# A change to a kernel

A Trainium2 kernel in raw Bass. Each change is traced through the code before it is run; then its result is given, and at the end why.

## The inputs

From the reference program:

~~~python
D_MODEL = 1024
BATCH = 1
SEQ = 256
DEPTH = 1
DEC_BATCH = 8
DEC_SEQ = 1
PAST_LEN = 2048
PAGE_SIZE = 128
HEAD_DIM = 64
N_HEADS = D_MODEL // HEAD_DIM
H_SB = N_HEADS // 2
H_DIL = N_HEADS - H_SB
D_SB = H_SB * HEAD_DIM
D_DIL = H_DIL * HEAD_DIM
ROT_DIM = HEAD_DIM // 4
ROPE_THETA = 500000.0
DILATED_PATTERNS = ((128, 1), (512, 4), (2048, 16))
WIN_MAX = max(w for w, _ in DILATED_PATTERNS)
Q_BLOCK = 128
SB_BIAS_INIT = -6.0
PEER_HEADS = 8
PEER_N_KEYS = 128
PEER_N_EXPERTS = PEER_N_KEYS * PEER_N_KEYS
PEER_D_KEY = 256
PEER_TOPK = 16
TOK_BLOCK = 128
NORM_EPS = 1e-6
kernel_name = "hymba_stickbreak_dilated_peer_step"
_drawn_inputs = setup_inputs
def setup_inputs(seed: int = 0) -> dict:
    key = jax.random.key(seed)
    ks = jax.random.split(key, 24)
    n_pages = PAST_LEN // PAGE_SIZE
    n_used = DEC_BATCH * n_pages
    n_phys = n_used + max(1, n_used // 4)
    buf = min(WIN_MAX, PAST_LEN)
    d_in = 3 * D_SB + 3 * D_DIL
    def nrm(k, shape, scale=1.0):
        return scale * jax.random.normal(k, shape, jnp.float32)
    page_table = jax.random.permutation(ks[0], n_phys)[:n_used].reshape(DEC_BATCH, n_pages).astype(jnp.int32)
    return {
        "x_prompt": nrm(ks[1], (BATCH, SEQ, D_MODEL)),
        "x_sample": nrm(ks[2], (DEC_BATCH, DEC_SEQ, D_MODEL)),
        "cache_sb_k": nrm(ks[3], (DEPTH, n_phys, PAGE_SIZE, H_SB, HEAD_DIM)),
        "cache_sb_v": nrm(ks[4], (DEPTH, n_phys, PAGE_SIZE, H_SB, HEAD_DIM)),
        "cache_dil_k": nrm(ks[5], (DEPTH, DEC_BATCH, buf, H_DIL, HEAD_DIM)),
        "cache_dil_v": nrm(ks[6], (DEPTH, DEC_BATCH, buf, H_DIL, HEAD_DIM)),
        "page_table": page_table,
        "c_prompt": nrm(ks[7], (BATCH, D_MODEL)),
        "c_sample": nrm(ks[8], (DEC_BATCH, D_MODEL)),
        "w_ada": nrm(ks[9], (DEPTH, D_MODEL, 6 * D_MODEL), 0.5 * D_MODEL ** -0.5),
        "b_ada": nrm(ks[10], (DEPTH, 6 * D_MODEL), 0.02),
        "norm_mix": 1.0 + nrm(ks[11], (DEPTH, D_MODEL), 0.02),
        "w_in": nrm(ks[12], (DEPTH, D_MODEL, d_in), D_MODEL ** -0.5),
        "sb_bias": SB_BIAS_INIT + nrm(ks[22], (DEPTH, H_SB), 0.1),
        "norm_out_sb": 1.0 + nrm(ks[13], (DEPTH, D_SB), 0.02),
        "norm_out_dil": 1.0 + nrm(ks[14], (DEPTH, D_DIL), 0.02),
        "w_out": nrm(ks[15], (DEPTH, D_MODEL, D_MODEL), D_MODEL ** -0.5),
        "norm_ffn": 1.0 + nrm(ks[16], (DEPTH, D_MODEL), 0.02),
        "w_peer_q": nrm(ks[17], (DEPTH, D_MODEL, PEER_HEADS * PEER_D_KEY), D_MODEL ** -0.5),
        "peer_sub_keys": nrm(ks[18], (DEPTH, PEER_HEADS, 2, PEER_N_KEYS, PEER_D_KEY // 2), (PEER_D_KEY // 2) ** -0.5),
        "peer_u": nrm(ks[19], (DEPTH, PEER_N_EXPERTS, D_MODEL), D_MODEL ** -0.5),
        "peer_v": nrm(ks[20], (DEPTH, PEER_N_EXPERTS, D_MODEL), PEER_HEADS ** -0.5),
        "norm_final": 1.0 + nrm(ks[21], (D_MODEL,), 0.02),
    }
def setup_inputs(seed=0):
    import zlib
    import numpy as np
    out = dict(_drawn_inputs(seed))
    spreads = {}
    factors = {'norm_mix': 2.949,
     'norm_out_sb': 8.0,
     'norm_out_dil': 8.0,
     'norm_ffn': 7.263,
     'norm_final': 2.753}
    for name, (base, spread) in spreads.items():
        noise = np.random.default_rng([zlib.crc32(name.encode()), seed]).standard_normal(out[name].shape)
        drawn = base * np.exp(spread * noise) if base else spread * noise
        out[name] = __import__('jax').numpy.asarray(drawn.astype(out[name].dtype))
    for name, factor in factors.items():
        out[name] = (out[name] * factor).astype(out[name].dtype)
    return out
~~~

## The kernel

This version passes the check below. Parts that the changes do not touch are left out, as marked.

~~~python
from contextlib import ExitStack
import numpy as np
import concourse.bass as bass
from concourse import mybir
F32 = mybir.dt.float32
I32 = mybir.dt.int32
U32 = mybir.dt.uint32
ALU = mybir.AluOpType
ACT = mybir.ActivationFunctionType
AX = mybir.AxisListType.X
P = 128
D = 1024
KC = D // P
SEQ = 256
NB = 8
NTOK = SEQ + NB
HD = 64
NH = 8
DG = NH * HD
NPG = 16
PAST = NPG * P
WC = 256
WSLOTS = 4
ADA_CH, QKV_CH, OUT_CH, PQ_CH = 6 * D // WC, 6 * DG // WC, D // WC, 2 * D // WC
QA, KA, VA, QB_, KB_, VB_ = (DG * n for n in range(6))
KVP = 2
KVS = 4
CPB = NPG // KVP
TOPK = 16
NKEY = 128
NSLOT = 8
DIL_ROWS = 96
UNITS = 2 * NH + 1
PAIRS = NB * NH
SHIFT1, SCALE1 = 2, 3
GATE1, SHIFT2, SCALE2, GATE2 = range(4)
EPS = 1e-6
SCALE = HD ** -0.5
LOWEST = -3.0e38
MASKED = -1.0e30
_CONST = {}
_at = 0
for _name, _n in (("ident", P), ("tri", P), ("ones", P), ("later", P), ("cnt", 384), ("dbias", 384),
                  ("scnt", 384), ("sbias", 384), ("rope", 48), ("hmask", DG), ("unit8", 64), ("rep8", 64), ("fold8", NB), ("iota", TOPK)):
    _CONST[_name] = (_at, _n)
    _at += _n
NCONST = _at
def constants():
    c = np.zeros((P, NCONST), np.float32)
    def put(name, a):
        at, n = _CONST[name]
        c[:a.shape[0], at:at + n] = a.reshape(a.shape[0], n)
    p, f = np.arange(P)[:, None], np.arange(P)[None, :]
    put("ident", (p == f).astype(np.float32))
    put("tri", (p >= f).astype(np.float32))
    put("ones", np.ones((P, P), np.float32))
    put("later", (p < f).astype(np.float32))
    def count(d):
        d = np.asarray(d)
        return sum(((d >= 0) & (d <= w) & (d % s == 0)).astype(np.float32) for w, s in ((128, 1), (512, 4), (2048, 16)))
    cnt = np.concatenate([count(p - f), count(P + p - f), count(p - f)], 1)
    put("cnt", cnt)
    put("dbias", np.where(cnt > 0, 0.0, MASKED).astype(np.float32))
    far = np.full(P, -1)
    mid, long = far.copy(), far.copy()
    mid[:DIL_ROWS] = 512 - 4 * np.arange(DIL_ROWS)
    mid[DIL_ROWS] = 0
    long[:DIL_ROWS] = 2048 - 16 * np.arange(DIL_ROWS)
    scnt = np.tile(count(np.concatenate([P - np.arange(P), mid, long])), (NB * NH, 1))
    put("scnt", scnt)
    put("sbias", np.where(scnt > 0, 0.0, MASKED).astype(np.float32))
    inv = np.float32(500000.0) ** (-np.arange(8, dtype=np.float32) / np.float32(8))
    pos = np.concatenate([np.arange(SEQ), np.full(P, PAST)]).astype(np.float32)
    ang = (pos[:, None] * inv[None, :]).astype(np.float32)
    rope = np.concatenate([np.cos(ang), np.sin(ang)], 1).reshape(3, P, 16).transpose(1, 0, 2)
    put("rope", np.ascontiguousarray(rope).astype(np.float32))
    put("hmask", (np.arange(NH)[:, None] == (np.arange(DG) // HD)[None, :]).astype(np.float32))
    put("unit8", np.tile(np.eye(8, dtype=np.float32).reshape(1, 64), (P, 1)))
    put("rep8", np.tile(np.eye(NB, dtype=np.float32), (1, NH)))
    put("fold8", np.tile(np.eye(NB, dtype=np.float32), (NH, 1)))
    put("iota", np.tile(np.arange(TOPK, dtype=np.float32), (P, 1)))
    return c
class Count:
    def __init__(self, sem, base=0):
        self.sem, self.base, self.n = sem, base, 0
    def inc(self, instruction):
        instruction.then_inc(self.sem, 1)
        self.n += 1
    def value(self):
        return self.base + self.n
    def wait(self, eng):
        eng.wait_ge(self.sem, self.value())
def build(nc, A):
    ctx = ExitStack()
    with ctx:
        def sb(name, shape, dt=F32):
            return ctx.enter_context(nc.sbuf_tensor(name, shape, dt))
        def sem(name):
            return ctx.enter_context(nc.semaphore(name))
        const = sb("const", [P, NCONST])
        def cst(name):
            at, n = _CONST[name]
            return const[:, at:at + n]
# ... lines 104 to 107 left out
        H = sb("H", [P, 3, D])
        HT = sb("HT", [P, KC * NTOK])
        QKV = sb("QKV", [P, 3, 6 * DG])
        R = sb("R", [P, NSLOT, 2 * D])
        Z = sb("Z", [P, 3, NPG * NB * NH])
# ... lines 113 to 124 left out
        selst = sb("selst", [NH, 2, NB])
        msk = sb("msk", [NH, DG])
        gall = sb("gall", [P, UNITS, TOPK])
        idx = sb("idx", [P, UNITS, TOPK], I32)
        idst = sb("idst", [P, 2, TOPK], I32)
        gst = sb("gst", [P, TOPK])
        dots = sb("dots", [P, TOPK])
        gel = sb("gel", [P, TOPK])
        wgt = sb("wgt", [P, TOPK])
        diag = sb("diag", [P, 4, P])
        hT = HT[:, :].rearrange("p (c n) -> p c n", c=KC)
        Rf = R[:, :, :].rearrange("p s n -> p (s n)")
        W = [R[:, s, :].rearrange("p (c n) -> p c n", c=KC) for s in range(WSLOTS)]
        KV = [Rf[:, WSLOTS * 2048 + s * 1024:WSLOTS * 2048 + (s + 1) * 1024].rearrange("p (g n) -> p g n", g=KVP)
              for s in range(KVS)]
        m_flat = m_all[:, :, :].rearrange("p s n -> p (s n)")
        DK = [m_flat[:, s * 3 * DG:(s + 1) * 3 * DG].rearrange("p (g n) -> p g n", g=3) for s in range(2)]
        subk = R[:, WSLOTS, :].rearrange("p (g n) -> p g n", g=16)
        QB = Rf[:, 6 * 2048:8 * 2048].rearrange("p (b n) -> p b n", b=NB)
        z4 = Z[:, 0, :].rearrange("p (g b h) -> p g b h", g=NPG, b=NB)
        z1, zt, zl = Z[:, 0, :], Z[:, 1, :], Z[:, 2, :]
        cwork = [Z[0:9, n, :] for n in range(3)]
        Hf = H[:, :, :].rearrange("p t n -> p (t n)")
        aw = [Hf[:, n * 768:(n + 1) * 768].rearrange("p (j n) -> p j n", j=2) for n in range(3)]
        stq = Hf[:, 2304:2560].rearrange("p (t n) -> p t n", t=2)
        stk = Hf[:, 2560:2816].rearrange("p (t n) -> p t n", t=2)
        qk = HT[:, 0:512]
        pT = HT[:, 512:1280].rearrange("p (j n) -> p j n", j=2)
        Qf = QKV[:, :, :].rearrange("p t n -> p (t n)")
        S = Qf[:, 0:UNITS * 2 * NKEY].rearrange("p (i c n) -> p i c n", i=UNITS, c=2)
        tw = Qf[:, 6144:9216]
        eq = Z[:, 0, 0:2 * 512].rearrange("p (j n) -> p j n", j=2)
        eqz = Z[:, 1, :]
        sc, rep, cand, crep, oh, oh2 = (tw[:, n * 256:(n + 1) * 256] for n in range(6))
        tsm = tw[:, 1536:2048]
        tv = [tsm[:, 0:16], tsm[:, 16:32]]
        tif = [tsm[:, 32:48], tsm[:, 48:64]]
        cv, ctop_d, ctop_e = tsm[:, 64:80], tsm[:, 80:96], tsm[:, 96:112]
        eidf, row_f, col_f, e1f, e2f = (tsm[:, 112 + 16 * n:128 + 16 * n] for n in range(5))
        tst = tsm[:, 200:204]
        tiu = [sb("tiu0", [P, TOPK], U32), sb("tiu1", [P, TOPK], U32)]
        ciu = sb("ciu", [P, TOPK], U32)
        cint = sb("cint", [P, 2, TOPK], U32)
        ps = ctx.enter_context(nc.psum_tensor("ps", [P, 8, 512], F32))
        names = """c_in x_in small_in w_used sel_ready ada_mm ada_ev bc_mm bc_ev cs_ready cT_mm cT_ev m1_ready
          h_ssq h_rt h_ready hT_mm hT_ev qkv_ev qb_mm qb_ev k_used rot_done new_out kv_out z_l z_abs z_suf
          z_s z_e zz_a dk_used qd_mm qd_ev dT_mm dm_ready de_ready dp_ready dU_mm pd_ev st_ready t_mm t_ev
          sc_mm s_l s_t s_L s_mm s_a s_e s_am o_mm o_ev d_zm d_e d_p d_tr d_pT d_o d_oe ast_ready v_used
          msk_ready oA_mm vd_used pdst_ready mskd_ready oB_mm mg_ready mg_mm mg_ev out_ev m2_ready bc2_mm
          bc2_ev pq_mm pq_ev score_mm score_ev top_done id_st g_st dot_done gel_done w_done diag_done
          e_used ff_ready f_rt y_ready y_out hr_mm hr_ev copied dve act
          kst dst sbs dis tks subk_in z_v topsm tope fin_in""".split()
        s = {n: sem(n) for n in names}
        w_ready = [sem(f"w_ready{n}") for n in range(WSLOTS)]
        k_ready = [sem(f"k_ready{n}") for n in range(KVS)]
        v_ready = [sem(f"v_ready{n}") for n in range(KVS)]
        dk_ready = [sem(f"dk_ready{n}") for n in range(2)]
        dv_ready = [sem(f"dv_ready{n}") for n in range(2)]
        e_ready = [sem(f"e_ready{n}") for n in range(NSLOT)]
        TP = [P, P, NB]
        DILS = ((0, P, bass.ds(PAST - P, P)), (1, DIL_ROWS, bass.ds(PAST - 512, DIL_ROWS, step=4)),
                (2, DIL_ROWS, bass.ds(0, DIL_ROWS, step=16)))
        block = ctx.enter_context(nc.Block())
        wait_value = {eng: eng.alloc_register("wait_value") for eng in (nc.vector, nc.tensor, nc.gpsimd)}
        def wait_apart(eng, semaphore, value):
            if not isinstance(value, int):
                eng.reg_mov(wait_value[eng], value)
                value = wait_value[eng]
            eng.wait_ge(s["c_in"], 64)
            eng.wait_ge(semaphore, value)
        @block.sync
        def _(sp):
            sp.dma_start(const[:, :], A["consts"]).then_inc(s["c_in"], 16)
            sp.dma_start(cwork[0], A["c9"]).then_inc(s["c_in"], 16)
            sp.dma_start(cwork[2], A["norm_mix"].to_broadcast([9, D])).then_inc(s["c_in"], 16)
            sp.dma_start(b24[:, :], A["b_ada"]).then_inc(s["c_in"], 16)
            for t in range(3):
                sp.dma_start(x[0:TP[t], t, :], A["x"][t * P:t * P + TP[t], :]).then_inc(s["x_in"], 16)
            sp.dma_start(nffn[:, :], A["norm_ffn"].to_broadcast([9, D])).then_inc(s["small_in"], 16)
            sp.dma_start(sbb[:, :], A["sb_bias"].to_broadcast([P, NH])).then_inc(s["small_in"], 16)
            sp.dma_start(gcol[:, :], A["g_out"]).then_inc(s["small_in"], 16)
            sp.dma_start(pages[:, :], A["pages"]).then_inc(s["small_in"], 16)
            sp.wait_ge(s["small_in"], 64)
            def page_chunk(b, c, cache, ready, waits):
                for sm, v in waits:
                    sp.wait_ge(sm, v)
                for g in range(KVP):
                    page = sp.value_load(pages[0:1, bass.ds(b * NPG + c * KVP + g, 1)], min_val=0, max_val=159)
                    sp.dma_start(KV[c % KVS][:, g, :],
                                 cache[bass.ds(page, 1)].rearrange("a p n -> (a p) n")).then_inc(ready[c % KVS], 16)
            def copy_window(b):
                for src, dst in ((A["dil_k"], A["dil_k_s"]), (A["dil_v"], A["dil_v_s"])):
                    n = (PAST - 1) * DG // 4
                    for q in range(4):
                        sp.dma_start(dst[bass.ds(b, 1), bass.ds(q * n, n)].rearrange("a (r n) -> (a r) n", r=P),
                                     src[bass.ds(b, 1), bass.ds(DG + q * n, n)].rearrange("a (r n) -> (a r) n", r=P)
                                     ).then_inc(s["copied"], 16)
            for c in range(CPB):
                page_chunk(0, c, A["sb_k"], k_ready, [(s["k_used"], c - KVS + 1)] if c >= KVS else [])
                if c == KVS - 1:
                    with sp.Fori(0, 2) as i:
                        copy_window(i)
            with sp.Fori(1, NB) as b:
                for c in range(CPB):
                    page_chunk(b, c, A["sb_k"], k_ready, [(s["k_used"], b * CPB + (c - KVS + 1))])
            sp.wait_ge(s["rot_done"], 1)
            sp.dma_start(A["dil_k_s"][:, (PAST - 1) * DG:], QKV[0:NB, 2, KB_:KB_ + DG]).then_inc(s["new_out"], 16)
            sp.dma_start(A["dil_v_s"][:, (PAST - 1) * DG:], QKV[0:NB, 2, VB_:VB_ + DG]).then_inc(s["new_out"], 16)
            for name, col in (("sb_k", KA), ("sb_v", VA), ("dil_k", KB_), ("dil_v", VB_)):
                for t in range(2):
                    sp.dma_start(A[name + "_p"][t * P:(t + 1) * P, :], QKV[:, t, col:col + DG]).then_inc(s["kv_out"], 16)
            for name, col in (("sb_k_n", KA), ("sb_v_n", VA)):
                sp.dma_start(A[name], QKV[0:NB, 2, col:col + DG]).then_inc(s["kv_out"], 16)
            sp.wait_ge(s["new_out"], 32)
            sp.wait_ge(s["h_ready"], 3)
            def window_keys(b, slot, src, new, ready, waits):
                for sm, v in waits:
                    sp.wait_ge(sm, v)
                rows = src[bass.ds(b, 1), :].rearrange("a (r n) -> (a r) n", n=DG)
                for g, n, sel in DILS:
                    sp.dma_start(DK[slot][0:n, g, :], rows[sel, :]).then_inc(ready[slot], 16)
                sp.dma_start(DK[slot][DIL_ROWS:DIL_ROWS + 1, 1, :],
                             new[bass.ds(b, 1), (PAST - 1) * DG:]).then_inc(ready[slot], 16)
            def value_pages(b, first=False):
                for c in range(CPB):
                    page_chunk(b, c, A["sb_v"], v_ready,
                               [] if first and c < KVS else [(s["v_used"], b * CPB + (c - KVS + 1))])
            for b in range(2):
                window_keys(b, b, A["dil_k"], A["dil_k_s"], dk_ready, [])
            sp.wait_ge(s["k_used"], NB * CPB)
            value_pages(0, first=True)
            with sp.Fori(1, NB // 2) as i:
                for j in range(2):
                    window_keys(i * 2 + j, j, A["dil_k"], A["dil_k_s"], dk_ready, [(s["dk_used"], i * 2 + (j - 1))])
                    value_pages(i * 2 + (j - 1))
            value_pages(NB - 1)
            for b in range(2):
                window_keys(b, b, A["dil_v"], A["dil_v_s"], dv_ready, [(s["dk_used"], NB)])
            with sp.Fori(1, NB // 2) as i:
                for j in range(2):
                    window_keys(i * 2 + j, j, A["dil_v"], A["dil_v_s"], dv_ready, [(s["vd_used"], i * 2 + (j - 1))])
            with sp.Fori(2, NB) as i:
                copy_window(i)
            sp.wait_ge(s["vd_used"], NB)
            sp.dma_start(subk, A["subk"].rearrange("p (g n) -> p g n", g=16)).then_inc(s["subk_in"], 16)
            sp.wait_ge(s["h_ready"], 6)
            sp.dma_start(m_all[:, SHIFT2, :], A["norm_final"].to_broadcast([P, D])).then_inc(s["fin_in"], 16)
            for n, (t, dst) in enumerate(((0, A["y_p"][0:P, :]), (1, A["y_p"][P:SEQ, :]), (2, A["y_s"]))):
                sp.wait_ge(s["y_ready"], n + 1)
                sp.dma_start(dst, H[0:TP[t], t, :]).then_inc(s["y_out"], 16)
            sp.wait_ge(s["kv_out"], 16 * 10)
            sp.wait_ge(s["copied"], 16 * 8 * NB)
            sp.wait_ge(s["y_out"], 48)
        @block.gpsimd
        def _(pool):
            rounds = (ADA_CH + QKV_CH + OUT_CH + PQ_CH) // WSLOTS
            for k in range(WSLOTS):
                pool.dma_start(R[:, k, :], A["wts"][k]).then_inc(w_ready[k], 16)
            with pool.Fori(1, rounds) as r:
                for k in range(WSLOTS):
                    pool.wait_ge(s["w_used"], r * WSLOTS + (k - WSLOTS + 1))
                    pool.dma_start(R[:, k, :], A["wts"][bass.ds(r * WSLOTS + k, 1)].rearrange("a p n -> (a p) n")
                                   ).then_inc(w_ready[k], 16)
            def head_rows(i, par, first):
                pool.wait_ge(s["top_done"], i + 1)
                pool.tensor_copy(idst[:, par, :], idx[:, bass.ds(i, 1), :].rearrange("p a n -> p (a n)")
                                 ).then_inc(s["id_st"], 1)
                wait_apart(pool, s["id_st"], i + 1)
                for k in range(TOPK):
                    if not (first and k < NSLOT):
                        wait_apart(pool, s["e_used"], i * TOPK + (k - NSLOT + 1))
                    pool.indirect_dma_start(
                        out=R[:, k % NSLOT, :], out_offset=None, in_=A["uv"],
                        in_offset=bass.IndirectOffsetOnAxis(ap=idst[:, par, k:k + 1], axis=0),
                    ).then_inc(e_ready[k % NSLOT], 16)
            head_rows(0, 0, True)
            head_rows(1, 1, False)
            with pool.Fori(1, NH) as i:
                head_rows(i * 2, 0, False)
                head_rows(i * 2 + 1, 1, False)
            pool.wait_ge(s["top_done"], UNITS)
            pool.tensor_copy(idst[:, 0, :], idx[:, UNITS - 1, :]).then_inc(s["id_st"], 1)
            pool.wait_ge(s["id_st"], UNITS)
            for k in range(TOPK):
                pool.wait_ge(s["e_used"], (UNITS - 1) * TOPK + (k - NSLOT + 1))
                pool.indirect_dma_start(
                    out=R[0:PAIRS, k % NSLOT, :], out_offset=None, in_=A["uv"],
                    in_offset=bass.IndirectOffsetOnAxis(ap=idst[0:PAIRS, 0, k:k + 1], axis=0),
                ).then_inc(e_ready[k % NSLOT], 16)
        @block.tensor
        def _(pe):
            def w_round(r, k):
                pe.wait_ge(w_ready[k], r * 16 + 16)
            pe.wait_ge(s["c_in"], 64)
            pe.wait_ge(s["cs_ready"], 1)
            for c in range(KC):
                last = pe.transpose(ps[:, 7, c * 9:(c + 1) * 9], cwork[0][:, c * P:(c + 1) * P], ident[0:9, 0:9])
            last.then_inc(s["cT_mm"], 1)
            pe.wait_ge(s["cT_ev"], 1)
            def ada_chunk(r, first, sel, k, bank):
                w_round(r + first, k)
                pe.wait_ge(s["sel_ready"], (r + sel) * WSLOTS + (k + 1))
                out = ps[0:9, bank + k % 2, 0:WC]
                for c in range(KC):
                    last = pe.matmul(out, cT[:, c, :], W[k][:, c, :], start=(c == 0), stop=False)
                last.then_inc(s["w_used"], 1)
                pe.matmul(out, bsel[:, k % 2, :], b24[:, :], start=False, stop=True).then_inc(s["ada_mm"], 1)
            def spread_rows(order, ready, value, mm, ev):
                pe.wait_ge(ready, value)
                n = 0
                for slot in order:
                    for h in range(2):
                        if n >= 4:
                            pe.wait_ge(ev, n - 3)
                        pe.matmul(ps[:, 4 + n % 4, :], ident[0:9, 8:9].to_broadcast([9, P]),
                                  m_rows[:, slot, h * 512:(h + 1) * 512], start=True, stop=True).then_inc(mm, 1)
                        n += 1
# ... lines 342 to 355 left out
            def project(base, r, k, ev, wait_ev):
                w_round(base // WSLOTS + r, k)
                if wait_ev is not None:
                    pe.wait_ge(ev, wait_ev)
                for t in range(3):
                    out = ps[0:TP[t], 2 * (k % 2) + t // 2, (t % 2) * WC:(t % 2 + 1) * WC]
                    for c in range(KC):
                        last = pe.matmul(out, hT[:, c, t * P:t * P + TP[t]], W[k][:, c, :],
                                         start=(c == 0), stop=(c == KC - 1))
                    if t == 2:
                        last.then_inc(s["w_used"], 1)
            with pe.Fori(0, 2) as r:
                for k in range(WSLOTS):
                    ada_chunk(r, 0, 0, k, 0)
# ... lines 370 to 376 left out
            for b in range(NB):
                if b >= 4:
                    pe.wait_ge(s["qb_ev"], b - 3)
                pe.matmul(ps[:, 4 + b % 4, :], ident[0:NB, b:b + 1].to_broadcast([NB, P]), QKV[0:NB, 2, QA:QA + DG],
                          start=True, stop=True).then_inc(s["qb_mm"], 1)
            with pe.Fori(1, QKV_CH // WSLOTS) as r:
                for k in range(WSLOTS):
                    project(base, r, k, s["qkv_ev"], r * WSLOTS + (k - 1))
            pe.wait_ge(s["qkv_ev"], QKV_CH)
            def turn_pair(i):
                pe.wait_ge(s["st_ready"], i + 1)
                for n, st in enumerate((stq, stk)):
                    for t in range(2):
                        last = pe.transpose(ps[:, 0, (2 * n + t) * P:(2 * n + t + 1) * P], st[:, t, :], ident)
                last.then_inc(s["t_mm"], 1)
                pe.wait_ge(s["t_ev"], i + 1)
            with pe.Fori(0, NH // 2) as g:
# ... lines 394 to 402 left out
                for j in range(2):
                    L = aw[1][:, j, :]
# ... lines 405 to 419 left out
                pe.wait_ge(s["o_ev"], g + 1)
            pe.wait_ge(s["k_used"], NB * CPB)
            pe.wait_ge(s["ada_ev"], ADA_CH)
            for b in range(NB):
# ... lines 424 to 435 left out
            def add_row(bank, j, first):
                return pe.matmul(ps[0:NB, bank, :], selst[:, j, :], msk[:, :], start=first, stop=True,
                                 skip_group_check=True)
            def pages_pv(i, j):
                pe.wait_ge(s["ast_ready"], i + 1)
                for c in range(CPB):
                    pe.wait_ge(v_ready[c % KVS], (i * 2 + (c // KVS + 1)) * 32)
                    for g in range(KVP):
                        last = pe.matmul(ps[0:NH, 6 + j, :], ast[:, j, c * KVP + g, :], KV[c % KVS][:, g, :],
                                         start=(c + g == 0), stop=(c * KVP + g == NPG - 1))
                    last.then_inc(s["v_used"], 1)
            def pages_row(i, j, first=False):
                wait_apart(pe, s["msk_ready"], i + 1)
                add_row(3, j, first).then_inc(s["oA_mm"], 1)
# ... lines 450 to 474 left out
            dilated_pair(0, first=True)
            with pe.Fori(1, NH // 2) as g:
                dilated_pair(g)
            pe.wait_ge(s["dk_used"], NB)
# ... lines 479 to 486 left out
            def window_pv(i, j, value):
                pe.wait_ge(s["pdst_ready"], i + 1)
                pe.wait_ge(dv_ready[j], value)
                for g, n in ((0, P), (1, DIL_ROWS + 1), (2, DIL_ROWS)):
                    last = pe.matmul(ps[0:NH, 6 + j, :], ast[0:n, j, g, :], DK[j][0:n, g, :],
                                     start=(g == 0), stop=(g == 2))
                last.then_inc(s["vd_used"], 1)
            def window_row(i, j, first=False):
                wait_apart(pe, s["mskd_ready"], i + 1)
                add_row(4, j, first).then_inc(s["oB_mm"], 1)
            window_pv(0, 0, 64)
            window_pv(1, 1, 64)
            window_row(0, 0, first=True)
            with pe.Fori(1, NB // 2) as i:
                window_pv(i * 2, 0, i * 64 + 64)
                window_row(i * 2 - 1, 1)
# ... lines 503 to 513 left out
            pe.wait_ge(s["hT_ev"], 10)
            pe.wait_ge(s["subk_in"], 16)
            base = ADA_CH + QKV_CH + OUT_CH
            def query_group(r, k, j, first):
                m = r * 8 + (2 * k + j)
                if j == 0:
                    w_round(base // WSLOTS + r, k)
                if not (first and 2 * k + j < 2):
                    pe.wait_ge(s["pq_ev"], m - 1)
                for c in range(KC):
                    last = pe.matmul(ps[:, j, 0:NTOK], W[k][:, c, j * P:(j + 1) * P], hT[:, c, :],
                                     start=(c == 0), stop=(c == KC - 1))
                last.then_inc(s["w_used"] if j else s["pq_mm"], 1)
            def score_group(r, k, j, first):
                m = r * 8 + (2 * k + j)
                pe.wait_ge(s["pq_ev"], m + 1)
                if not (first and 2 * k + j < 2):
                    pe.wait_ge(s["score_ev"], m - 1)
                for t in range(2):
                    last = pe.matmul(ps[:, 2 + j, t * P:(t + 1) * P], eq[:, j, t * P:(t + 1) * P],
                                     subk[:, bass.ds(m, 1), :].rearrange("p a n -> p (a n)"), start=True, stop=True)
                last.then_inc(s["score_mm"], 1)
            def pq_round(r, first):
                for k in range(WSLOTS):
                    for j in range(2):
                        query_group(r, k, j, first)
                    for j in range(2):
                        score_group(r, k, j, first)
            pq_round(0, True)
            with pe.Fori(1, 2) as r:
                pq_round(r, False)
            pe.wait_ge(s["pq_ev"], 16)
            for j in range(2):
                for h in range(NH):
                    m = 2 * h + j
                    last = pe.matmul(ps[0:PAIRS, 0, j * NKEY:(j + 1) * NKEY], eqz[:, m * PAIRS:(m + 1) * PAIRS],
                                     subk[:, m, :], start=(h == 0), stop=(h == NH - 1))
            last.then_inc(s["score_mm"], 1)
            for q in range(2):
                last = pe.matmul(ps[0:PAIRS, 6 + q, :], cst("rep8")[0:NB, :], H[0:NB, 2, q * 512:(q + 1) * 512],
                                 start=True, stop=True)
            last.then_inc(s["hr_mm"], 1)
            pe.wait_ge(s["hr_ev"], 1)
            pe.wait_ge(s["score_ev"], 17)
            def experts(t, banks):
                for q in range(2):
                    pe.matmul(ps[:, banks + q, :], zeroP, H[:, t, q * 512:(q + 1) * 512], start=True, stop=False,
                              skip_group_check=True)
                with pe.Fori(0, NH) as h:
                    for k in range(TOPK):
                        pe.wait_ge(s["diag_done"], h * TOPK + (t * 128 + k + 1))
                        for q in range(2):
                            last = pe.matmul(ps[:, banks + q, :], diag[:, k % 4, :],
                                             R[:, k % NSLOT, D + q * 512:D + (q + 1) * 512],
                                             start=False, stop=False, skip_group_check=True)
                        last.then_inc(s["e_used"], 1)
            zeroP = tw[:, 2048:2048 + P]
            pe.wait_ge(s["z_v"], 1)
            experts(0, 4)
            experts(1, 6)
            for k in range(TOPK):
                pe.wait_ge(s["diag_done"], (UNITS - 1) * TOPK + k + 1)
                for q in range(2):
                    last = pe.matmul(ps[0:NB, q, :], diag[0:PAIRS, k % 4, 0:NB],
                                     R[0:PAIRS, k % NSLOT, D + q * 512:D + (q + 1) * 512],
                                     start=(k == 0), stop=(k == TOPK - 1))
                last.then_inc(s["e_used"], 1)
        @block.scalar
        def _(act):
# ... lines 583 to 587 left out
            def stage_sel(a, k):
                act.activation(bsel[:, k % 2, :], ident[0:ADA_CH, bass.ds(a, 1)].to_broadcast([ADA_CH, 9]), ACT.Copy
                               ).then_inc(s["sel_ready"], 1)
            def ada_ev(r, sel, k, slot, bank):
                a = (r + sel) * WSLOTS + k
                act.wait_ge(s["ada_mm"], a + 1)
                act.activation(m_rows[:, bass.ds(slot, 1), k * WC:(k + 1) * WC].rearrange("p a n -> p (a n)"),
                               ps[0:9, bank + k % 2, 0:WC], ACT.Copy).then_inc(s["ada_ev"], 1)
                stage_sel(a + 2, k)
            stage_sel(0, 0)
            stage_sel(1, 1)
            with act.Fori(0, 2) as r:
                for k in range(WSLOTS):
                    ada_ev(r, 0, k, r + SHIFT1, 0)
            def spread_ev(order, mm, ev):
                for n, slot in enumerate(q for q in order for _ in range(2)):
                    act.wait_ge(mm, n + 1)
                    act.activation(m_all[:, slot, (n % 2) * 512:(n % 2 + 1) * 512], ps[:, 4 + n % 4, :], ACT.Copy
                                   ).then_inc(ev, 1)
# ... lines 607 to 609 left out
            def turn_ev(n0, mm, ev):
                for n in range(5):
                    act.wait_ge(mm, n0 + n + 1)
                    if n < 4:
                        t, half = divmod(n, 2)
                        act.activation(hT[:, 4 * half:4 * half + 4, t * P:(t + 1) * P],
                                       ps[:, n, :].rearrange("p (c n) -> p c n", c=4), ACT.Copy).then_inc(ev, 1)
                    else:
                        act.activation(hT[:, :, SEQ:NTOK], ps[:, 4, 0:64].rearrange("p (c n) -> p c n", c=KC), ACT.Copy
                                       ).then_inc(ev, 1)
            turn_ev(0, s["hT_mm"], s["hT_ev"])
            def qkv_ev(r, k):
                n = r * WSLOTS + k
                act.wait_ge(s["w_used"], n + (8 + 1))
                act.activation(QKV[:, 0:2, bass.ds(n * WC, WC)],
                               ps[:, 2 * (k % 2), :].rearrange("p (t n) -> p t n", t=2), ACT.Copy)
                act.activation(QKV[0:NB, 2, bass.ds(n * WC, WC)], ps[0:NB, 2 * (k % 2) + 1, 0:WC], ACT.Copy
                               ).then_inc(s["qkv_ev"], 1)
            for k in range(WSLOTS):
                qkv_ev(0, k)
            def queries_ev(mm, ev):
                for b in range(NB):
                    act.wait_ge(mm, b + 1)
                    act.activation(QB[:, b, :], ps[:, 4 + b % 4, :], ACT.Copy).then_inc(ev, 1)
            queries_ev(s["qb_mm"], s["qb_ev"])
            with act.Fori(1, QKV_CH // WSLOTS) as r:
                for k in range(WSLOTS):
                    qkv_ev(r, k)
            def stage_pair(i, g, colq, colk):
                act.activation(stq, QKV[:, 0:2, bass.ds(colq + g * P, P)], ACT.Copy)
                act.activation(stk, QKV[:, 0:2, bass.ds(colk + g * P, P)], ACT.Copy).then_inc(s["st_ready"], 1)
                act.wait_ge(s["t_mm"], i + 1)
                act.activation(qk, ps[:, 0, :], ACT.Copy).then_inc(s["t_ev"], 1)
            act.wait_ge(s["rot_done"], 1)
            with act.Fori(0, NH // 2) as g:
                stage_pair(g, g, QA, KA)
                act.wait_ge(s["s_l"], g * 2 + 2)
# ... lines 647 to 667 left out
            act.activation(z1, z1, ACT.Exp).then_inc(s["zz_a"], 1)
            def stage_b(i, j, first, src, ready, used):
                if not first:
                    act.wait_ge(used, i - 1)
                act.activation(ast[:, j, 0:src.shape[1], :], src[:, :, bass.ds(i * NH, NH)], ACT.Copy)
                act.activation(selst[:, j, :], cst("unit8")[0:NH, bass.ds(i * NB, NB)], ACT.Copy).then_inc(ready, 1)
            zsrc = Z[:, 0, :].rearrange("p (g n) -> p g n", g=NPG)
            act.wait_ge(s["zz_a"], 1)
            def dilated_pair(g, first=False):
                stage_pair(g + 4, g, QB_, KB_)
                for j in range(2):
                    stage_b(g * 2 + j, j, first, zsrc, s["ast_ready"], s["oA_mm"])
                act.wait_ge(s["d_zm"], g + 1)
                for j in range(2):
                    for n, c in enumerate((slice(0, 128), slice(128, 384))):
                        last = act.activation(aw[0][:, j, c], aw[0][:, j, c], ACT.Exp,
                                              bias=stat[:, 20 + 2 * j + n:21 + 2 * j + n], scale=SCALE)
                last.then_inc(s["d_e"], 1)
                act.wait_ge(s["d_tr"], g + 1)
                act.activation(pT, ps[:, 1:3, 0:384], ACT.Copy).then_inc(s["d_pT"], 1)
            dilated_pair(0, first=True)
            with act.Fori(1, NH // 2) as g:
                dilated_pair(g)
            act.wait_ge(s["dm_ready"], 1)
# ... lines 692 to 697 left out
            stage_b(1, 1, True, pd[:, :, :], s["pdst_ready"], s["oB_mm"])
            with act.Fori(1, NB // 2) as i:
                for j in range(2):
                    stage_b(i * 2 + j, j, False, pd[:, :, :], s["pdst_ready"], s["oB_mm"])
            spread_ev((GATE1, SHIFT2, SCALE2, GATE2), s["bc2_mm"], s["bc2_ev"])
            act.wait_ge(s["ff_ready"], 1)
            act.activation(stat[:, 4:10], stat[:, 10:16], ACT.Sqrt).then_inc(s["f_rt"], 1)
            act.wait_ge(s["h_ssq"], 2)
            act.activation(stat[:, 4:7], stat[:, 0:3], ACT.Sqrt).then_inc(s["h_rt"], 1)
            turn_ev(5, s["hT_mm"], s["hT_ev"])
            def pq_ev(r, k, first):
                for j in range(2):
# ... lines 710 to 712 left out
                    else:
                        act.wait_ge(s["w_used"], r * 4 + (ADA_CH + QKV_CH + OUT_CH + k + 1))
                    if not (first and k == 0):
                        act.wait_ge(s["score_mm"], m - 1)
                    act.activation(eqz[:, bass.ds(r * (4 * (2 * PAIRS + NB)) + (k * (2 * PAIRS + NB) + j * PAIRS), NB)],
# ... lines 718 to 727 left out
            for k in range(WSLOTS):
                pq_ev(0, k, True)
            with act.Fori(1, 2) as r:
                for k in range(WSLOTS):
                    pq_ev(r, k, False)
            act.wait_ge(s["score_mm"], 17)
            act.activation(S[0:PAIRS, UNITS - 1, :, :], ps[0:PAIRS, 0, 0:2 * NKEY].rearrange("p (c n) -> p c n", c=2),
                           ACT.Copy).then_inc(s["score_ev"], 1)
            act.wait_ge(s["hr_mm"], 1)
            act.activation(H[0:PAIRS, 2, :].rearrange("p (a n) -> p a n", a=2), ps[0:PAIRS, 6:8, :], ACT.Copy
                           ).then_inc(s["hr_ev"], 1)
            def top_exp(i):
                act.wait_ge(s["topsm"], i + 1)
                act.activation(ctop_e, ctop_d, ACT.Exp).then_inc(s["tope"], 1)
# ... lines 742 to 757 left out
            def head_weights(i, first=False, top=None, decode=False):
                for k in weights(i):
                    if not (first and k < 4):
                        act.wait_ge(s["e_used"], i * TOPK + (k - 3))
                    if decode:
                        act.activation(diag[0:PAIRS, k % 4, 0:NB], cst("fold8")[0:PAIRS, :], ACT.Copy,
                                       scale=wgt[0:PAIRS, k:k + 1]).then_inc(s["diag_done"], 1)
                    else:
                        act.activation(diag[:, k % 4, :], ident, ACT.Copy, scale=wgt[:, k:k + 1]
                                       ).then_inc(s["diag_done"], 1)
                    if top is not None and k == 13:
                        top_exp(top)
            def final_root(t):
                act.wait_ge(s["ff_ready"], t + 2)
                act.activation(stat[0:TP[t], 17:18], stat[0:TP[t], 16:17], ACT.Sqrt).then_inc(s["f_rt"], 1)
            top_exp(0)
            top_exp(1)
            head_weights(0, first=True, top=2)
            with act.Fori(1, NH) as h:
                head_weights(h, top=h + 2)
            final_root(0)
            with act.Fori(0, NH - 1) as h:
                head_weights(h + 8, top=h + 10)
            head_weights(2 * NH - 1)
# ... lines 782 to 785 left out
        def _(dve):
            ch = Count(s["dve"])
            def step(ins):
                ch.inc(ins)
                ch.wait(dve)
# ... lines 791 to 798 left out
            def sums(n):
                for t in range(3):
                    last = dve.tensor_tensor_reduce(H[0:TP[t], t, :], x[0:TP[t], t, :], x[0:TP[t], t, :], 1.0, 0.0,
                                                    ALU.mult, ALU.add, stat[0:TP[t], t:t + 1])
                step(last)
                dve.tensor_scalar(stat[:, 0:3], stat[:, 0:3], 1.0 / D, EPS, ALU.mult, ALU.add).then_inc(s["h_ssq"], 1)
                dve.wait_ge(s["h_rt"], n)
                step(dve.reciprocal(stat[:, 0:3], stat[:, 4:7]))
            def modulate(scale, shift):
                for t in range(3):
                    n = TP[t]
                    a, b = (m_all[:, scale, :], m_all[:, shift, :]) if t < 2 else (m_rows[0:NB, scale, :], m_rows[0:NB, shift, :])
                    step(dve.scalar_tensor_tensor(H[0:n, t, :], x[0:n, t, :], stat[0:n, t:t + 1], a, ALU.mult, ALU.mult))
                    dve.tensor_tensor(H[0:n, t, :], H[0:n, t, :], b, ALU.add).then_inc(s["h_ready"], 1)
# ... lines 813 to 820 left out
            def page_scores(b, chunks):
                kc = Count(s["kst"], b * CPB + chunks[0])
                for c in chunks:
                    dve.wait_ge(k_ready[c % KVS], b * 64 + 32 * (c // KVS + 1))
                    kv = KV[c % KVS]
                    q = QB[:, bass.ds(b, 1), :].to_broadcast([P, KVP, DG])
                    kc.inc(dve.tensor_tensor(kv, kv, q, ALU.mult))
                    kc.wait(dve)
                    dve.tensor_reduce(z4[:, c * KVP:(c + 1) * KVP, bass.ds(b, 1), :].rearrange("p g a h -> p g (a h)"),
                                      kv.rearrange("p g (h d) -> p g h d", h=NH), AX, ALU.add).then_inc(s["k_used"], 1)
            with dve.Fori(0, NB // 2) as b:
                page_scores(b, range(CPB))
            dve.wait_ge(s["qkv_ev"], QKV_CH)
            for t in range(3):
# ... lines 835 to 846 left out
            def both(a):
                return a.rearrange("p j (n k) -> p j n k", n=3)[:, :, bass.ds(0, 2, step=2), :]
            lat = later.rearrange("p (a b k) -> p a b k", a=1, b=1).to_broadcast([P, 2, 2, P])
            with dve.Fori(0, NH // 2) as g:
                dve.wait_ge(s["sc_mm"], g + 1)
                for j in range(2):
# ... lines 853 to 871 left out
                dve.tensor_copy(QKV[:, 0:2, bass.ds(QA + g * P, P)], ps[:, 5, 0:256].rearrange("p (t n) -> p t n", t=2)
                                ).then_inc(s["o_ev"], 1)
            dve.wait_ge(s["k_used"], NB * CPB)
            dve.wait_ge(s["small_in"], 64)
            zv = z1.rearrange("p (n h) -> p n h", h=NH)
# ... lines 877 to 892 left out
            def window_scores(g, j):
                dve.wait_ge(dk_ready[j], g * 64 + 64)
                kv = DK[j]
                kc = Count(s["dst"], g * 2 + j)
                kc.inc(dve.tensor_tensor(kv, kv, QB[:, bass.ds(g * 2 + j, 1), :].to_broadcast([P, 3, DG]), ALU.mult))
                kc.wait(dve)
                dve.tensor_reduce(zd[:, :, bass.ds(g * (2 * NH) + j * NH, NH)],
                                  kv.rearrange("p g (h d) -> p g h d", h=NH), AX, ALU.add).then_inc(s["dk_used"], 1)
            def block_rows(i, j, first, mm, per, ready, used):
                dve.wait_ge(mm, i * per + per)
                if not first:
                    dve.wait_ge(used, i)
                dve.tensor_tensor(msk[:, :], ps[0:NH, 6 + j, :], cst("hmask")[0:NH, :], ALU.mult).then_inc(ready, 1)
            def page_rows(i, j, first=False):
                block_rows(i, j, first, s["v_used"], CPB, s["msk_ready"], s["oA_mm"])
            def dilated_pair(g, first=False):
                window_scores(g, 0)
# ... lines 910 to 922 left out
                for j in range(2):
                    for n, cc in enumerate((slice(0, 128), slice(128, 384))):
                        last = dve.tensor_tensor_reduce(aw[0][:, j, cc], aw[0][:, j, cc], cst("cnt")[:, cc], 1.0, 0.0,
                                                        ALU.mult, ALU.add, stat[:, 24 + 2 * j + n:25 + 2 * j + n])
# ... lines 927 to 941 left out
            dilated_pair(0, first=True)
            with dve.Fori(1, NH // 2) as g:
                dilated_pair(g)
            dve.wait_ge(s["dT_mm"], 1)
# ... lines 946 to 953 left out
            dve.wait_ge(s["oA_mm"], NB)
            window_args = (s["vd_used"], 1, s["mskd_ready"], s["oB_mm"])
            block_rows(0, 0, True, *window_args)
            block_rows(1, 1, False, *window_args)
            with dve.Fori(1, NB // 2) as i:
                for j in range(2):
                    block_rows(i * 2 + j, j, False, *window_args)
# ... lines 961 to 974 left out
            step(last)
            dve.tensor_scalar(stat[:, 10:16], stat[:, 10:16], 1.0 / DG, EPS, ALU.mult, ALU.add).then_inc(s["ff_ready"], 1)
            dve.wait_ge(s["f_rt"], 1)
            step(dve.reciprocal(stat[:, 10:16], stat[:, 4:10]))
            for t in range(3):
# ... lines 980 to 1016 left out
            def top16(tk, vals, where, row, spare):
                wait_apart(dve, tk.sem, tk.value())
                tk.inc(dve.max(vals[:, 0:8], row))
                wait_apart(dve, tk.sem, tk.value())
                dve.max_index(where[:, 0:8], vals[:, 0:8], row)
                tk.inc(dve.match_replace(spare, vals[:, 0:8], row, LOWEST))
                wait_apart(dve, tk.sem, tk.value())
                tk.inc(dve.max(vals[:, 8:16], spare))
                wait_apart(dve, tk.sem, tk.value())
                tk.inc(dve.max_index(where[:, 8:16], vals[:, 8:16], spare))
            def grid(a):
                return a.rearrange("p (k j) -> p k j", k=TOPK)
            def along(a, dim):
                if dim == 1:
                    return a.rearrange("p (k j) -> p k j", j=1).to_broadcast([P, TOPK, TOPK])
                return a.rearrange("p (k j) -> p k j", k=1).to_broadcast([P, TOPK, TOPK])
            TOPSTEPS = 22
# ... lines 1034 to 1077 left out
            def dot_rows(i, t, n=P, choosing=()):
                parts = iter(choosing)
                for k in range(TOPK):
                    dve.wait_ge(e_ready[k % NSLOT], i * 32 + 16 * (k // NSLOT + 1))
                    u = R[0:n, k % NSLOT, 0:D]
                    dve.tensor_tensor_reduce(u, u, H[0:n, t, :], 1.0, 0.0, ALU.mult, ALU.add, dots[0:n, k:k + 1]
                                             ).then_inc(s["dot_done"], 1)
                    if k % 4 == 3:
                        next(parts, None)
            def finish(t, bank, acc, value, gate):
# ... lines 1088 to 1096 left out
                dve.tensor_scalar(stat[0:n, 16:17], stat[0:n, 18:19], 1.0 / D, EPS, ALU.mult, ALU.add
                                  ).then_inc(s["ff_ready"], 1)
                dve.wait_ge(s["f_rt"], t + 2)
                step(dve.reciprocal(stat[0:n, 19:20], stat[0:n, 17:18]))
                dve.scalar_tensor_tensor(H[0:n, t, :], x[0:n, t, :], stat[0:n, 19:20], m_all[0:n, SHIFT2, :], ALU.mult, ALU.mult
                                         ).then_inc(s["y_ready"], 1)
            dve.wait_ge(s["score_ev"], 17)
            for i in range(2):
                for _ in choose(i):
                    pass
            with dve.Fori(0, NH) as h:
                dot_rows(h, 0, choosing=choose(h + 2))
            finish(0, 4, s["e_used"], NH * TOPK, m_all[:, GATE2, :])
            with dve.Fori(0, NH - 1) as h:
                dot_rows(h + 8, 1, choosing=choose(h + 10))
            dot_rows(2 * NH - 1, 1)
            dve.wait_ge(s["hr_ev"], 1)
            dot_rows(2 * NH, 2, n=PAIRS)
            finish(1, 6, s["e_used"], 2 * NH * TOPK, m_all[:, GATE2, :])
            finish(2, 0, s["e_used"], UNITS * TOPK, m_rows[0:NB, GATE2, :])
_OUTS = [("y_p", (SEQ, D), (1, SEQ, D)), ("y_s", (NB, D), (NB, 1, D)),
         ("sb_k_p", (SEQ, DG), (1, 1, SEQ, NH, HD)), ("sb_v_p", (SEQ, DG), (1, 1, SEQ, NH, HD)),
         ("dil_k_p", (SEQ, DG), (1, 1, SEQ, NH, HD)), ("dil_v_p", (SEQ, DG), (1, 1, SEQ, NH, HD)),
         ("sb_k_n", (NB, DG), (1, NB, 1, NH, HD)), ("sb_v_n", (NB, DG), (1, NB, 1, NH, HD)),
         ("dil_k_s", (NB, PAST * DG), (1, NB, PAST, NH, HD)), ("dil_v_s", (NB, PAST * DG), (1, NB, PAST, NH, HD))]
def kernel(**inputs):
    import concourse.bacc as _bacc
    from concourse.bass_utils import run_bass_kernel_spmd as _run
    a = {k: np.asarray(v) for k, v in inputs.items()}
    def chunks(w):
        return w.reshape(KC, P, -1, WC).transpose(2, 1, 0, 3).reshape(-1, P, KC * WC)
    arrays = {
# ... lines 1129 to 1138 left out
        "wts": np.concatenate([chunks(w) for w in (a["w_ada"][0][:, :2 * D], a["w_in"][0], a["w_ada"][0][:, 2 * D:],
                                                   a["w_out"][0], a["w_peer_q"][0])], 0),
        "subk": a["peer_sub_keys"].reshape(16, NKEY, P).transpose(2, 0, 1).reshape(P, 16 * NKEY),
        "sb_k": a["cache_sb_k"].reshape(-1, P, DG),
        "sb_v": a["cache_sb_v"].reshape(-1, P, DG),
        "dil_k": a["cache_dil_k"].reshape(NB, PAST * DG),
        "dil_v": a["cache_dil_v"].reshape(NB, PAST * DG),
        "uv": np.concatenate([a["peer_u"][0], a["peer_v"][0]], -1),
    }
    arrays = {k: np.ascontiguousarray(v) for k, v in arrays.items()}
    nc = _bacc.Bacc("TRN2", target_bir_lowering=False, num_devices=1)
    A = {k: nc.dram_tensor("in_" + k, v.shape, mybir.dt.from_np(v.dtype), kind="ExternalInput").ap()
         for k, v in arrays.items()}
    for name, shape, _ in _OUTS:
        A[name] = nc.dram_tensor("out_" + name, shape, F32, kind="ExternalOutput").ap()
# ... lines 1154 to 1157 left out
~~~

## The check

Each version is built for the chip and then run in the instruction-level simulator with its race detector on. The run must end, and the outputs must be finite and agree with the reference within bounds. A version can fail by a data race, a semaphore race, a deadlock, NaN or inf, wrong values, a read of memory that it has not written, or a refusal by the build. The simulator fills memory that was never written with NaN and refuses most reads of bytes that still belong to an earlier tile.

## Change 1, to the kernel above

~~~diff
--- before.py
+++ after.py
@@ -34,6 +34,7 @@
 PAIRS = NB * NH
 SHIFT1, SCALE1 = 2, 3
 GATE1, SHIFT2, SCALE2, GATE2 = range(4)
+EARLY_COPIES = 2
 EPS = 1e-6
 SCALE = HD ** -0.5
 LOWEST = -3.0e38
@@ -172,7 +173,7 @@
           sc_mm s_l s_t s_L s_mm s_a s_e s_am o_mm o_ev d_zm d_e d_p d_tr d_pT d_o d_oe ast_ready v_used
           msk_ready oA_mm vd_used pdst_ready mskd_ready oB_mm mg_ready mg_mm mg_ev out_ev m2_ready bc2_mm
           bc2_ev pq_mm pq_ev score_mm score_ev top_done id_st g_st dot_done gel_done w_done diag_done
-          e_used ff_ready f_rt y_ready y_out hr_mm hr_ev copied dve act
+          e_used ff_ready f_rt y_ready y_out hr_mm hr_ev dve act
           kst dst sbs dis tks subk_in z_v topsm tope fin_in""".split()
         s = {n: sem(n) for n in names}
         w_ready = [sem(f"w_ready{n}") for n in range(WSLOTS)]
@@ -180,6 +181,7 @@
         v_ready = [sem(f"v_ready{n}") for n in range(KVS)]
         dk_ready = [sem(f"dk_ready{n}") for n in range(2)]
         dv_ready = [sem(f"dv_ready{n}") for n in range(2)]
+        copied = [sem(f"copied{n}") for n in range(2)]
         e_ready = [sem(f"e_ready{n}") for n in range(NSLOT)]
         TP = [P, P, NB]
         DILS = ((0, P, bass.ds(PAST - P, P)), (1, DIL_ROWS, bass.ds(PAST - 512, DIL_ROWS, step=4)),
@@ -213,16 +215,18 @@
                     sp.dma_start(KV[c % KVS][:, g, :],
                                  cache[bass.ds(page, 1)].rearrange("a p n -> (a p) n")).then_inc(ready[c % KVS], 16)
             def copy_window(b):
-                for src, dst in ((A["dil_k"], A["dil_k_s"]), (A["dil_v"], A["dil_v_s"])):
+                for m, (src, dst) in enumerate(((A["dil_k"], A["dil_k_s"]), (A["dil_v"], A["dil_v_s"]))):
                     n = (PAST - 1) * DG // 4
                     for q in range(4):
+                        if not (isinstance(b, int) and b * 8 + m * 4 + q < 2):
+                            sp.wait_ge(copied[q % 2], b * 64 + 16 * (m * 2 + q // 2))
                         sp.dma_start(dst[bass.ds(b, 1), bass.ds(q * n, n)].rearrange("a (r n) -> (a r) n", r=P),
                                      src[bass.ds(b, 1), bass.ds(DG + q * n, n)].rearrange("a (r n) -> (a r) n", r=P)
-                                     ).then_inc(s["copied"], 16)
+                                     ).then_inc(copied[q % 2], 16)
             for c in range(CPB):
                 page_chunk(0, c, A["sb_k"], k_ready, [(s["k_used"], c - KVS + 1)] if c >= KVS else [])
                 if c == KVS - 1:
-                    with sp.Fori(0, 2) as i:
+                    for i in range(EARLY_COPIES):
                         copy_window(i)
             with sp.Fori(1, NB) as b:
                 for c in range(CPB):
@@ -263,17 +267,18 @@
             with sp.Fori(1, NB // 2) as i:
                 for j in range(2):
                     window_keys(i * 2 + j, j, A["dil_v"], A["dil_v_s"], dv_ready, [(s["vd_used"], i * 2 + (j - 1))])
-            with sp.Fori(2, NB) as i:
+            sp.wait_ge(s["v_used"], NB * CPB)
+            sp.dma_start(subk, A["subk"].rearrange("p (g n) -> p g n", g=16)).then_inc(s["subk_in"], 16)
+            with sp.Fori(EARLY_COPIES, NB) as i:
                 copy_window(i)
-            sp.wait_ge(s["vd_used"], NB)
-            sp.dma_start(subk, A["subk"].rearrange("p (g n) -> p g n", g=16)).then_inc(s["subk_in"], 16)
             sp.wait_ge(s["h_ready"], 6)
             sp.dma_start(m_all[:, SHIFT2, :], A["norm_final"].to_broadcast([P, D])).then_inc(s["fin_in"], 16)
             for n, (t, dst) in enumerate(((0, A["y_p"][0:P, :]), (1, A["y_p"][P:SEQ, :]), (2, A["y_s"]))):
                 sp.wait_ge(s["y_ready"], n + 1)
                 sp.dma_start(dst, H[0:TP[t], t, :]).then_inc(s["y_out"], 16)
             sp.wait_ge(s["kv_out"], 16 * 10)
-            sp.wait_ge(s["copied"], 16 * 8 * NB)
+            for n in range(2):
+                sp.wait_ge(copied[n], 16 * 4 * NB)
             sp.wait_ge(s["y_out"], 48)
         @block.gpsimd
         def _(pool):
~~~

### Trace

**Step 1. The hunks, in order.**
- Constant `EARLY_COPIES = 2`, a Python integer.
- The name `copied` leaves the semaphore string.
- A list `copied` of two semaphores is added.
- `copy_window` gains `m` from `enumerate`, a wait before each DMA, and increments on `copied[q % 2]`. It touches DRAM only (`dil_k`, `dil_v` to `dil_k_s`, `dil_v_s`).
- The early copies run in a Python loop instead of `sp.Fori(0, 2)`.
- Late in the sync program, the wait `vd_used >= NB` goes, `v_used >= NB * CPB` comes in, and the `subk` load (R slot 4) moves ahead of the late copies.
- The final wait on 16\*8\*NB becomes two waits on 16\*4\*NB.

**Step 2. Semaphore supply and names.** The string held 106 names and the lists 24, so 130 in all. The new total is 105 + 26 = 131, below the 256 per core. Every printed use of `s["copied"]` is replaced: the increment and the final wait. `copied` is bound before the sync block runs, and the engine closures see it. The local `n` in `copy_window` is separate from the `n` of the final loop.

**Step 3. Do the early waits ask for the right counts?** Each window issues 8 DMAs, 4 on each semaphore, so 64 per semaphore per window.
- b=0, m=0: q=0 and q=1 have index 0 and 1, below 2, and skip the wait. q=2 waits `copied[0] >= 16`, with one earlier DMA on it. q=3 waits `copied[1] >= 16`, also with one earlier.
- b=0, m=1: q=0 and 1 wait 32; q=2 and 3 wait 48. Two and three earlier DMAs on each semaphore, so exact.
- b=1, m=0, q=0: index 8, so it waits 64. Four earlier, exact. b=1, m=1, q=3 waits 64+48 = 112, with seven earlier, exact.

No wait asks for an increment that has not yet been issued.

**Step 4. Loop trips.** In the `Fori`, `isinstance(b, int)` is false or, were it true, b\*8 is at least 16; either way the wait is emitted. b=2, q=0 waits 128, and the early copies supplied 2\*64 = 128. b=4, m=1, q=2 waits 256+48 = 304: 16 + 3 = 19 earlier DMAs give 304. b=7, m=1, q=3 waits 448+48 = 496 with 31 earlier, and its own increment brings 512. The final wait is 16\*4\*8 = 512 on each. Exact.

**Step 5. Can different increments meet one of these waits?** The Trainium skill's DMA page says two DMAs in flight on one semaphore can let a wait pass before the earlier one has landed. Here a DMA on `copied[q % 2]` is issued only after every earlier one on that semaphore has its full 16. At most one is in flight per semaphore, so each threshold has one way to be reached. The two unguarded DMAs sit on different semaphores. The final waits come with only the last DMA of each parity possibly outstanding. The question closes on `sp.wait_ge(copied[q % 2], b * 64 + 16 * (m * 2 + q // 2))`.

**Step 6. Can SP block for ever in a copy?** The added waits depend only on DMAs already issued by SP. None depends on PE, ACT, DVE or Pool. SP stops during the 16 early copies, so page chunk 4 is issued later, but chunks 0 to 3 are already issued and DVE waits for the rest on `k_ready`. Nothing the copies need comes from DVE. This is delay, with no cycle.

**Step 7. DRAM overlap of the copies.** n = 2047\*512/4 = 262016, and 128\*2047 = 262016, so the rearrange divides. Quarter q writes `[q*n, (q+1)*n)`, ending at 2047\*512 for q=3. The new row begins at `(PAST - 1) * DG` = 2047\*512. They are disjoint, so the `new_out` writes and the `window_keys` reads of that last row do not meet the copies. The windows otherwise read `A["dil_k"]` and `A["dil_v"]`, which nothing writes. Static `bass.ds(0, 1)` and `bass.ds(1, 1)` have the form `window_keys(b, b, ...)` uses with Python integers.

**Step 8. Who still owns R slot 4 when `subk` lands?** `subk = R[:, WSLOTS, :]` covers flat columns 8192 to 10239. `KV` slot s starts at 8192 + 1024\*s, so `subk` covers KV[0] and KV[1]. The last users are the value pages. PE per sample i increments `v_used` 8 times, after each chunk's last matmul, giving 64 after sample 7. Matmuls start and complete in program order per the Trainium skill's TensorE page, so 64 means every read of KV[0] and KV[1] is done.

The writes there are covered too. For i=7, c=4 PE waits `v_ready[0] >= (14 + 2) * 32` = 512, which is all 32 page DMAs on that slot, and c=5 does the same for slot 1. DVE's in-place products in KV end before `k_used` reaches 64, and the value loads waited for `sp.wait_ge(s["k_used"], NB * CPB)`. Closed by the new `v_used` wait.

**Step 9. What did the removed `vd_used >= NB` protect?** SP has already passed `vd_used >= 6` at i=3, j=1 of the value windows. Only windows 4 to 7 may still be running (4 and 5 only in their `msk` and `window_row` steps): they read `DK[0]`, `DK[1]` (in `m_all`), `ast`, `msk`, `selst` and `pd`. `DK` is not in R. Weight slots are R 0 to 3, and `QB` is R 6 and 7. The storage of `pd` and `zd` is declared in left-out lines. The printed views of R contain neither, and nothing printed places them in slot 4.

**Step 10. Does the removed wait matter to the later `m_all` write?** The `norm_final` load writes `m_all[:, SHIFT2, :]`, columns 1024 to 2047, which overlaps both `DK` slots. It waits for `h_ready >= 6`. DVE makes increments 4 to 6 in the second `modulate`, after its window `block_rows` calls, the last of which waits `vd_used >= 8` (i=7, per=1). So PE's last `DK` reads still precede that load through DVE, and modulate's own reads precede the count. The value-window DMAs landed before PE read them, by `pe.wait_ge(dv_ready[j], value)`. Closed by `sp.wait_ge(s["h_ready"], 6)`.

**Step 11. Readers and successors of `subk`.** PE still executes `pe.wait_ge(s["subk_in"], 16)` before the first score matmul. The expert gathers into slot 4 start after `top_done`, and the printed chooser starts after `score_ev >= 17`, itself behind the matmuls that read `subk`. An earlier load does not shift this order.

**Step 12. Operand legality.** The new instructions are waits on SP and the same DRAM copies. Register expressions in `sp.wait_ge` followed by a dynamic DMA already occur in `window_keys`. `v_used` is met by PE work needing only pages SP issued before this point, so that wait cannot stall.

**Step 13. Weighing.** The counts are exact for all 64 copies, one DMA per semaphore is in flight, and no cycle appears. The riskiest new access is the earlier `subk` load over KV[0] and KV[1], closed by `sp.wait_ge(s["v_used"], NB * CPB)`. What remains is the unprinted placement of `pd`. The forecast is that the version passes.

Verdict before the run: it passes the check (chance of passing: 93 in 100).

### Result

The version passed the check.

## Why change 1 passed

A near version failed with a semaphore race:

~~~text
SemaphoreRace: SP (I-179) waits for semaphore $193 copied >= 16, which can be met by SP (I-176) (incremented it to 16) and also by SP (I-177) (incremented it to 32): on hardware the wait may pass after either.
~~~

From that version to this one:

~~~diff
--- before.py
+++ after.py
@@ -174,5 +174,5 @@
           msk_ready oA_mm vd_used pdst_ready mskd_ready oB_mm mg_ready mg_mm mg_ev out_ev m2_ready bc2_mm
           bc2_ev pq_mm pq_ev score_mm score_ev top_done id_st g_st dot_done gel_done w_done diag_done
-          e_used ff_ready f_rt y_ready y_out hr_mm hr_ev copied dve act
+          e_used ff_ready f_rt y_ready y_out hr_mm hr_ev dve act
           kst dst sbs dis tks subk_in z_v topsm tope fin_in""".split()
         s = {n: sem(n) for n in names}
@@ -182,4 +182,5 @@
         dk_ready = [sem(f"dk_ready{n}") for n in range(2)]
         dv_ready = [sem(f"dv_ready{n}") for n in range(2)]
+        copied = [sem(f"copied{n}") for n in range(2)]
         e_ready = [sem(f"e_ready{n}") for n in range(NSLOT)]
         TP = [P, P, NB]
@@ -219,8 +220,8 @@
                     for q in range(4):
                         if not (isinstance(b, int) and b * 8 + m * 4 + q < 2):
-                            sp.wait_ge(s["copied"], b * 128 + 16 * (m * 4 + q - 1))
+                            sp.wait_ge(copied[q % 2], b * 64 + 16 * (m * 2 + q // 2))
                         sp.dma_start(dst[bass.ds(b, 1), bass.ds(q * n, n)].rearrange("a (r n) -> (a r) n", r=P),
                                      src[bass.ds(b, 1), bass.ds(DG + q * n, n)].rearrange("a (r n) -> (a r) n", r=P)
-                                     ).then_inc(s["copied"], 16)
+                                     ).then_inc(copied[q % 2], 16)
             for c in range(CPB):
                 page_chunk(0, c, A["sb_k"], k_ready, [(s["k_used"], c - KVS + 1)] if c >= KVS else [])
@@ -277,5 +278,6 @@
                 sp.dma_start(dst, H[0:TP[t], t, :]).then_inc(s["y_out"], 16)
             sp.wait_ge(s["kv_out"], 16 * 10)
-            sp.wait_ge(s["copied"], 16 * 8 * NB)
+            for n in range(2):
+                sp.wait_ge(copied[n], 16 * 4 * NB)
             sp.wait_ge(s["y_out"], 48)
         @block.gpsimd
~~~

The copies could most easily have broken at their new throttle. `sp.wait_ge(copied[q % 2], b * 64 + 16 * (m * 2 + q // 2))` is placed before each copy except the first two, which use different semaphores. Each threshold equals 16 times the copies already issued on that semaphore. The next copy on it therefore starts only after all earlier ones have delivered their full count, and one copy per semaphore is in flight.

The near version kept two copies in flight on one semaphore. Its wait, `b * 128 + 16 * (m * 4 + q - 1)`, gives 16 at b=0, m=0, q=2, after two copies. The message names I-176 and I-177 as increments that can each meet `copied >= 16`; these are likely the q=0 and q=1 copies, with I-179 the q=2 wait.

The rule comes from the message and also from the Trainium skill's DMA page: a copy's sixteen engines finish independently, so a count short of the full sum of two copies in flight on one semaphore does not say which one landed.

The moved `subk` load is the other risk. It covers KV[0] and KV[1], whose last readers are the value-page matmuls. `sp.wait_ge(s["v_used"], NB * CPB)` asks for 64, the total of those increments.

The trace in hindsight. The forecast was right. Step 5 decided it, with the counts of steps 3 and 4, which recount correctly: 16, 32 and 48 for b=0, 112 before the last copy of b=1, 304, 496 and 512. Step 8 closed the `subk` load.

Step 12 is false in "needing only pages SP issued before this point": `pages_pv` also waits `ast_ready`, which ACT supplies. SP has by then passed `vd_used >= 6`, and the printed order on PE puts `window_pv` after the `dilated_pair` calls, whose body is partly left out.

Step 9 rested on left-out lines for where `pd` is stored. The pass settles that doubt for the simulator only; a chip run is not run.

To carry over. When DMA copies are throttled to two in flight by a semaphore wait, check that every increment a wait does not count is ordered after that wait or after the increments it counts; here each threshold is the full count of all earlier copies on that semaphore, so the next copy's increments come after the wait.
